# A change to a kernel

A Trainium2 kernel in raw Bass. Each change is traced through the code before it is run; then its result is given, and at the end why.

## The inputs

From the reference program:

~~~python
D_MODEL = 2048
BATCH = 1
SEQ = 256
DEPTH = 1
DEC_BATCH = 8
DEC_SEQ = 1
PAST_LEN = 2048
PAGE_SIZE = 128
N_META = 16
S5_WIDTH = D_MODEL // 2
S5_GROUP_CH = 16
S5_GROUPS = S5_WIDTH // S5_GROUP_CH
S5_STATE = 64
HG_WIDTH = D_MODEL - S5_WIDTH
HG_HEAD_DIM = 128
HG_HEADS = HG_WIDTH // HG_HEAD_DIM
HG_CHUNK = 64
IN_WIDTH = S5_WIDTH + 4 * HG_WIDTH
N_EXPERT_GROUPS = 4
EXPERTS_PER_GROUP = 8
N_EXPERTS = N_EXPERT_GROUPS * EXPERTS_PER_GROUP
EXPERT_TOP_K = 2
EXPERT_HIDDEN = D_MODEL // 4
EPS = 1e-6
kernel_name = "hymba_s5_hgrn2_hmoe_step"
~~~

The reference program's inputs, by name, type and shape:

~~~text
x_prompt: float32 [1, 256, 2048]
x_sample: float32 [8, 1, 2048]
state_s5_re: float32 [1, 8, 64, 64]
state_s5_im: float32 [1, 8, 64, 64]
state_hgrn: float32 [1, 8, 8, 128, 128]
meta_tokens: float32 [16, 2048]
norm_mix: float32 [1, 2048]
w_in: float32 [1, 2048, 5120]
s5_A_re: float32 [1, 64, 64]
s5_A_im: float32 [1, 64, 64]
s5_log_step: float32 [1, 64]
s5_B_re: float32 [1, 64, 64, 16]
s5_B_im: float32 [1, 64, 64, 16]
s5_C_re: float32 [1, 64, 16, 64]
s5_C_im: float32 [1, 64, 16, 64]
s5_D: float32 [1, 1024]
s5_w_glu: float32 [1, 1024, 1024]
s5_b_glu: float32 [1, 1024]
s5_out_gain: float32 [1, 1024]
hg_lb_logits: float32 [2, 1024]
hg_out_gain: float32 [1, 1024]
w_out: float32 [1, 2048, 2048]
norm_ffn: float32 [1, 2048]
w_coarse: float32 [1, 2048, 4]
b_coarse: float32 [1, 4]
w_fine: float32 [1, 2048, 32]
b_fine: float32 [1, 32]
w_gate: float32 [1, 32, 2048, 512]
w_up: float32 [1, 32, 2048, 512]
w_down: float32 [1, 32, 512, 2048]
norm_final: float32 [2048]
~~~

## The kernel

This version passes the check below. Parts that the changes do not touch are left out, as marked.

~~~python
import math
from contextlib import ExitStack
import concourse.bass as bass
from concourse import mybir
F32 = mybir.dt.float32
I32 = mybir.dt.int32
U32 = mybir.dt.uint32
U8 = mybir.dt.uint8
ALU = mybir.AluOpType
ACT = mybir.ActivationFunctionType
AX = mybir.AxisListType
P = 128
EPS = 1e-6
MAGIC = 1.5 * 2.0 ** 23
TWO_PI_HI = 6.28125
TWO_PI_LO = 2 * math.pi - TWO_PI_HI
PI_BELOW = 3.1415925
BIG = 1024.0
LOWEST = -3.0e38
class Chain:
    def __init__(self, eng, sem):
        self.eng, self.sem, self.n = eng, sem, 0
    def add(self, ins):
        ins.then_inc(self.sem, 1)
        self.n += 1
    def settle(self):
        self.eng.wait_ge(self.sem, self.n)
    def link(self, ins):
        self.add(ins)
        self.settle()
def hymba_step(nc, t):
    SEQ, D = t["x_prompt"].shape[1:]
    NS = t["x_sample"].shape[0]
    NM = t["meta_tokens"].shape[0]
    TP = NM + SEQ
    T = TP + NS
    TT = [P, P, T - 2 * P]
    KD = D // P
    G5, P5, C5 = t["s5_B_re"].shape[1:]
    W5 = G5 * C5
    N5 = W5 // P
    NJ = G5 * P5 // P
    HG = t["hg_out_gain"].shape[1]
    NH = HG // P
    NE, _, FH = t["w_gate"].shape[1:]
    NG = t["w_coarse"].shape[2]
    EG = NE // NG
    KF = FH // P
    CB = 256
    CAP = 64
    ROUNDS = -(-T // CAP)
    LAST = TP - 2 * P
    assert D == 2 * W5 == 2 * HG and NE % 2 == 0 and T <= 3 * P and NS == NH and TT[2] == LAST + NS
    ctx = ExitStack()
    with ctx:
        def sb(name, shape, dt=F32):
            return ctx.enter_context(nc.sbuf_tensor(name, shape, dt))
        def sem(name):
            return ctx.enter_context(nc.semaphore(name))
        SLOT = KD * CB
        ring = sb("ring", [P, 6, SLOT])
        AR_N = 5 * N5 * T + KD * T + 2 * 33 * NJ + 8536
        arena = sb("arena", [P, AR_N])
        ident = sb("ident", [P, P])
        ones = sb("ones", [P, P])
        upper = sb("upper", [P, P])
        vecs = sb("vecs", [P, 80])
        sc5 = sb("sc5", [P, 6, NJ])
        masks = sb("masks", [P, 8, P], U8)
        eps_col = sb("eps_col", [P, 1])
        token_stats = sb("token_stats", [P, 8])
        lb, one_minus_lb, lb_tmp = sb("lb", [P, NH]), sb("one_minus_lb", [P, NH]), sb("lb_tmp", [P, 3, NH])
        parity = sb("parity", [P, 3])
        fs, ks = (sb(n, [P, NH, NS]) for n in ("f_samples", "k_samples"))
        chunk_decay = [sb(f"chunk_decay{i}", [P, 2]) for i in range(2)]
        class Carver:
            def __init__(self, base, at):
                self.base, self.at = base, at
            def __call__(self, *shape):
                n = math.prod(shape)
                v = self.base[:, self.at:self.at + n]
                self.at += n
                if len(shape) > 1:
                    names = "abcd"[:len(shape)]
                    v = v.rearrange(f"p ({' '.join(names)}) -> p {' '.join(names)}",
                                    **{n_: s for n_, s in zip(names, shape)})
                return v
        upair = ring[:, 4:6, :].rearrange("p a n -> p (a n)")
        c = Carver(arena, 0)
        uT, gT = c(N5, T), c(NH, T)
        gT_at, x1_at = N5 * T, c.at
        qT, GT, kT = c(NH, T), c(NH, T), c(NH, T)
# ... lines 93 to 101 left out
        NHST = 3
# ... lines 103 to 110 left out
        rms5 = c(T)
        assert c.at <= AR_N
        LV = [64, 32, 16, 8, 4, 2, 1]
        LW = [TP if b <= 8 else 2 * P for b in LV]
        LO = [sum(LW[:i]) for i in range(len(LV))]
        c = Carver(arena, rest_at)
        QK = [c(sum(LW)), c(sum(LW))]
# ... lines 118 to 124 left out
        fin_rows, o_rows = c(2, 3, P), c(2, P)
# ... lines 126 to 132 left out
        BT, CT = [c(N5, P), c(N5, P)], [c(N5, P), c(N5, P)]
# ... lines 134 to 136 left out
        sgT = c(N5, T)
# ... lines 138 to 177 left out
        PL = c(3, NE + 1, 3)
# ... lines 179 to 186 left out
        PB = [ctx.enter_context(nc.psum_tensor(f"bank{i}", [P, 512], F32)) for i in range(8)]
        xn_dram = nc.dram_tensor("xn_rows", [T, D], F32, kind="Internal").ap()
        v_dram = nc.dram_tensor("v_samples", [NS, HG], F32, kind="Internal").ap()
        y_dram = nc.dram_tensor("expert_rows", [2 * T, D], F32, kind="Internal").ap()
        V_MIX, V_FFN, V_D, V_BGLU, V_G5, V_LB0, V_LB1, V_GH = 0, KD, 32, 40, 48, 56, 64, 72
        def sems(names):
            return [sem(n) for n in names.split()]
        x_loaded, vec_loaded, s5_loaded, wr_loaded = sems("x_loaded vec_loaded s5_loaded wr_loaded")
# ... lines 195 to 201 left out
        proj_done, proj_read, v_summed, g_done, g_read, silu_done = sems(
            "proj_done proj_read v_summed g_done g_read silu_done")
        bu_done, bu_read, turn_ready, turn_used = sems("bu_done bu_read turn_ready turn_used")
        h_ready, h_used, y_done, y5_ready, fin_copied = sems("h_ready h_used y_done y5_ready fin_copied")
        gelu_done, k_ready, lnf_done, G_ready = sems("gelu_done k_ready lnf_done G_ready")
        diff_ready, exp_ready, qk_ready, att_done, att_read = sems("diff_ready exp_ready qk_ready att_done att_read")
        kgt_done, kgt_copied, st_done, st_ready, o_done, o_copied = sems("kgt_done kgt_copied st_done st_ready o_done o_copied")
# ... lines 209 to 212 left out
        os_copied, os_turned, samp_copied = sems("os_copied os_turned samp_copied")
        glu_done, glu_read, y5g_ready, sq_ready, ss_done, rt_ready, yT_ready = sems(
            "glu_done glu_read y5g_ready sq_ready ss_done rt_ready yT_ready")
        fin_t, fin_read, fin_stored = sems("fin_t fin_read fin_stored")
        x_again, out_done, x1_ready = sems("x_again out_done x1_ready")
        r_rms, r_rstd, xn2_ready, xn2_stored, xt2_done, xt2_copied = sems(
            "r_rms r_rstd xn2_ready xn2_stored xt2_done xt2_copied")
        logit_done, sm_in, sm_exp, route_ready, rank_done, lists_ready = sems(
            "logit_done sm_in sm_exp route_ready rank_done lists_ready")
        oh_ready, list_done, idx_ready, tr_done, xgT_ready, wait_carried = sems(
            "oh_ready list_done idx_ready tr_done xgT_ready wait_carried")
        gathered, scattered = ([sem(f"{n}{i}") for i in range(2)] for n in ("gathered", "scattered"))
# ... lines 225 to 229 left out
        PART_AT = {"u": 0, "q": W5, "f": W5 + HG, "v": W5 + 2 * HG, "g": W5 + 3 * HG}
        NB = W5 // CB
        STEPS = [(part, m) for part in "ufqv" for m in range(NB)]
        NW, NO = len(STEPS), D // CB
        PRE_SLOTS = 4
        HEAD_BLOCKS = [("g", 0, 2), ("glu", 0, 4), ("g", 1, 4), ("g", 2, 6), ("glu", 1, 8), ("g", 3, 8)]
        G_BLOCK = [NW + i for i, blk in enumerate(HEAD_BLOCKS) if blk[0] == "g"]
        GLU_BLOCK = [NW + i for i, blk in enumerate(HEAD_BLOCKS) if blk[0] == "glu"]
        OUT_AT = NW + len(HEAD_BLOCKS)
        NPRE = OUT_AT + NO
        FILLS = [len(range(s, NPRE, PRE_SLOTS)) for s in range(4)] + [0, 0]
        MOE_SLOT = (2, 3, 0, 1)
        EIGHTHS = 8
# ... lines 243 to 246 left out
        STEP_OF = {j: n for (n, _), j in S5_TILES.items()}
        assert len(S5_TILES) == NJ
        PARAMETERS_AT = [(NB - 2, 0), (NB - 1, 0), (NB - 1, 4)]
        def half_tiles(n, b):
            per_half = EIGHTHS if STEPS[n][0] == "v" else EIGHTHS // 2
            return [S5_TILES[n, q] for q in range(b * per_half, min((b + 1) * per_half, EIGHTHS)) if (n, q) in S5_TILES]
        CHUNKS = ((0, P), (P, P), (2 * P, LAST))
        F_TILE = min(j for j in range(NJ) if STEPS[STEP_OF[j]][0] == "q") + 1
        LN_STEP = STEP_OF[F_TILE + NH - 1] + 1
        G_TILE = NJ - NH
        assert STEP_OF[G_TILE] > LN_STEP
        def token_rows(tile):
            meta, prompt, sample = t["meta_tokens"], t["x_prompt"][0], t["x_sample"][:, 0]
            if tile == 0:
                return [(0, meta), (NM, prompt[0:P - NM])]
            if tile == 1:
                return [(0, prompt[P - NM:2 * P - NM])]
            return [(0, prompt[2 * P - NM:SEQ]), (LAST, sample)]
        def slot(s, k):
            return ring[:, s, :].rearrange("p (k n) -> p k n", k=k)
        def run_rounds(eng, one_round):
            one_round(0)
            eng.wait_ge(lists_ready, 1)
            extra = eng.value_load(extra_i[0:1, 0:1], min_val=0, max_val=ROUNDS - 1)
            with eng.If(extra > 0):
                with eng.Fori(0, extra) as r:
                    one_round(r + 1)
        def is_first(R):
            return isinstance(R, int)
# ... lines 276 to 278 left out
            def load_gate_up(e, q):
                w = t["w_gate"] if q % 2 == 0 else t["w_up"]
                half = D // 2
                src = w[0][bass.ds(e, 1), (q // 2) * half:(q // 2 + 1) * half, :]
                sp.dma_start(slot(MOE_SLOT[q], KD // 2), src.rearrange("a (k p) n -> p (a k) n", p=P)) \
                    .then_inc(slot_loaded[MOE_SLOT[q]], 16)
            def load_down(e, s):
                half = FH // 2
                src = t["w_down"][0][bass.ds(e, 1), (s - 4) * half:(s - 3) * half, :]
                sp.dma_start(slot(s, KF // 2), src.rearrange("a (k p) n -> p (a k) n", p=P)) \
                    .then_inc(slot_loaded[s], 16)
# ... lines 290 to 315 left out
            def load_S0(b):
                if b >= 3:
                    sp.wait_ge(os_done, b - 2)
                    sp.wait_ge(S0_stored[b % 3], 16 * (b // 3))
                else:
                    sp.wait_ge(y5_ready, N5)
                    sp.wait_ge(v_summed, NB)
                sp.dma_start(S0[b % 3], t["state_hgrn"][0, b].rearrange("h k v -> k h v")).then_inc(S0_loaded[b % 3], 16)
            def spread_v(b):
                if b:
                    sp.wait_ge(S1_ready, b)
                sp.dma_start(vk, v_dram[b:b + 1, :].broadcast_to([P, HG])).then_inc(v_spread, 16)
# ... lines 328 to 360 left out
            def round_loads(R):
                with sp.Fori(1 if is_first(R) else 0, NE) as e:
                    x = e + R * NE
                    for q in range(4):
                        sp.wait_ge(gate_up_done, x * 2 + (q // 2 - 1))
                        load_gate_up(e, q)
                    for s in (4, 5):
                        sp.wait_ge(down_done, x * 2 + (s - 5))
                        load_down(e, s)
# ... lines 370 to 395 left out
        def _(act):
# ... lines 397 to 413 left out
            def token_rms(src, scratch, signal):
                for tile in range(3):
                    n = TT[tile]
                    step.link(nc.scalar.activation(scratch[0:n, :], src[0:n, tile, :], ACT.Square,
                                                   accum_out=token_stats[0:n, tile:tile + 1]))
                for tile in range(3):
                    n = TT[tile]
                    s = token_stats[0:n, tile:tile + 1]
                    nc.scalar.activation(s, s, ACT.Sqrt, bias=eps_col[0:n, :], scale=1.0 / D).then_inc(signal, 1)
# ... lines 423 to 454 left out
            def keep_last(j):
                act.wait_ge(h_ready, j + 1)
                nc.scalar.activation(fin[:, :, :, j], Hst[j % NHST][:, :, TP - 1:T], ACT.Copy).then_inc(fin_copied, 1)
# ... lines 458 to 474 left out
            keep_last(NJ - 1)
            act.wait_ge(y5_ready, N5)
            nc.scalar.activation(uT, uT, ACT.Gelu_apprx_tanh).then_inc(gelu_done, 1)
            def keep_g(i):
                act.wait_ge(g_done, i + 1)
                nc.scalar.activation(gT[:, i, :], PB[2][:, 0:T], ACT.Copy).then_inc(g_read, 1)
            def exponents(h):
                b = h % 2
                act.wait_ge(G_ready, h + 1)
                act.wait_ge(diff_ready, h + 1)
                nc.scalar.activation(QK[b], QK[b], ACT.Exp)
                if h >= 2:
                    act.wait_ge(o_done, h - 1)
                    act.wait_ge(st_ready, 3 * (h - 1))
                nc.scalar.activation(qG[b], GT[:, h, 0:TP], ACT.Exp)
                nc.scalar.activation(chunk_decay[b][:, :], GT[:, h, 2 * P - 1:TP:LAST], ACT.Exp)
                for c0, n in CHUNKS:
                    ins = nc.scalar.activation(kG[b][:, c0:c0 + n], GT[:, h, c0:c0 + n], ACT.Exp,
                                               bias=GT[:, h, c0 + n - 1:c0 + n], scale=-1.0)
                ins.then_inc(exp_ready, 1)
# ... lines 495 to 497 left out
            for h in range(NH):
                b = h % 2
                act.wait_ge(glu_done, h + 1)
                nc.scalar.activation(sgT[:, h, :], PB[2][:, 0:T], ACT.Sigmoid,
                                     bias=vecs[:, V_BGLU + h:V_BGLU + h + 1]).then_inc(glu_read, 1)
                act.wait_ge(kgt_done, h + 1)
                nc.scalar.activation(kGt[b][:, 0:2, :], PB[7][:, 0:2 * P].rearrange("p (a n) -> p a n", a=2), ACT.Copy)
                nc.scalar.activation(kGt[b][0:LAST, 2, :], PB[7][0:LAST, 2 * P:3 * P], ACT.Copy).then_inc(kgt_copied, 1)
                if h + 1 < NH:
                    exponents(h + 1)
                    keep_g(h + 1)
                act.wait_ge(o_done, h + 1)
                nc.scalar.activation(kT[:, h, 0:TP], PB[6][:, 0:TP], ACT.Copy).then_inc(o_copied, 1)
            act.wait_ge(g_read, NH)
            nc.scalar.activation(gT, gT, ACT.Silu).then_inc(silu_done, 1)
            act.wait_ge(y5g_ready, 1)
            nc.scalar.activation(sgT, uT, ACT.Square).then_inc(sq_ready, 1)
            act.wait_ge(samp_copied, 4)
            act.wait_ge(o_copied, NH)
            nc.scalar.activation(qT, kT, ACT.Square).then_inc(sq_ready, 1)
            act.wait_ge(ss_done, 1)
            nc.scalar.activation(rms5, PB[3][:, 0:T], ACT.Sqrt, bias=eps_col[:, :], scale=1.0 / W5).then_inc(rt_ready, 1)
            for h in range(NH):
                act.wait_ge(ss_done, h + 2)
                nc.scalar.activation(GT[:, h, :], PB[4 + h % 2][:, 0:T], ACT.Sqrt, bias=eps_col[:, :],
                                     scale=1.0 / P).then_inc(rt_ready, 1)
            for z in range(2):
                act.wait_ge(fin_t, z + 1)
                nc.scalar.activation(fin_rows[0:3 * NJ, z, :, :], PB[z][0:3 * NJ, 0:3 * P].rearrange("p (a n) -> p a n", a=3),
                                     ACT.Copy).then_inc(fin_read, 1)
            act.wait_ge(fin_read, 2)
            for z, (pn, sn) in enumerate((("s5_re_prompt", "s5_re_sample"), ("s5_im_prompt", "s5_im_sample"))):
                act.dma_start(t[pn][0, 0].rearrange("(j g) p -> j (g p)", g=2), fin_rows[0:NJ, z, 0, :]).then_inc(fin_stored, 16)
                rows = t[sn][0].rearrange("b (j g) p -> (b j) (g p)", g=2)
                act.dma_start(rows[0:2 * NJ], fin_rows[NJ:3 * NJ, z, 0, :]).then_inc(fin_stored, 16)
                act.dma_start(rows[2 * NJ:5 * NJ], fin_rows[0:3 * NJ, z, 1, :]).then_inc(fin_stored, 16)
                act.dma_start(rows[5 * NJ:8 * NJ], fin_rows[0:3 * NJ, z, 2, :]).then_inc(fin_stored, 16)
            act.wait_ge(fin_stored, 16 * 8)
            act.wait_ge(x1_ready, 2 * NO)
            act.wait_ge(S0_stored[2], 16 * len(range(2, NS, 3)))
            token_rms(x1, yout[0], r_rms)
            act.wait_ge(r_rstd, 1)
            for tile in range(3):
                n = TT[tile]
                nc.scalar.activation(xn_rows[0:n, tile, :], x1[0:n, tile, :], ACT.Copy,
                                     scale=token_stats[0:n, 3 + tile:4 + tile]).then_inc(xn2_ready, 1)
                act.wait_ge(xn2_ready, tile + 1)
                act.dma_start(xn_dram[tile * P:tile * P + n, :], xn_rows[0:n, tile, :]).then_inc(xn2_stored, 16)
# ... lines 546 to 548 left out
            nc.scalar.activation(dv, dv, ACT.Exp).then_inc(sm_exp, 1)
            nc.scalar.activation(chunk_decay[0][:, :], chunk_decay[0][:, :], ACT.Copy).then_inc(rows_ready, 1)
            def round_act(R):
                with act.Fori(0, NE // 2) as i:
# ... lines 553 to 572 left out
        def _(pool):
            def made(ins):
                ins.then_inc(pool_consts, 1)
# ... lines 576 to 590 left out
            for j in range(NJ):
                b = j % 2
                if j >= 2:
                    pool.wait_ge(turn_used, j - 1)
                A = [turn_table[:, z, j, 16:33].unsqueeze(2).broadcast_to([P, 17, 16]) for z in range(2)]
                B = [turn_table[:, z, j, 0:16].unsqueeze(1).broadcast_to([P, 17, 16]) for z in range(2)]
                def out(x, z):
                    return x[:, z].rearrange("p (a b) -> p a b", b=16)
# ... lines 599 to 605 left out
                step.add(pool.tensor_tensor(turn[b][:, 1], t1[:, 1], t2[:, 1], ALU.add))
                step.settle()
                pool.engine_nop().then_inc(turn_ready, 1)
            pool.wait_ge(y5_ready, N5)
            for h in range(NH):
                b = h % 2
                pool.wait_ge(G_ready, h + 1)
                if h >= 2:
                    pool.wait_ge(att_done, 8 * (h - 1))
                for l, B in enumerate(LV):
# ... lines 616 to 628 left out
            def gather(g, p):
                pool.wait_ge(idx_ready, g + 1)
                pool.sem_inc(wait_carried, 1)
                pool.indirect_dma_start(out=xg[p][0:CAP, :], out_offset=None, in_=xn_dram,
                                        in_offset=bass.IndirectOffsetOnAxis(ap=idx_tok[p][:, 0:1], axis=0),
                                        bounds_check=last_token, oob_is_err=False).then_inc(gathered[p], 16)
# ... lines 635 to 656 left out
        def _(pe):
# ... lines 658 to 674 left out
            def last_tile(bank, lhs, w):
                for k in range(KD):
                    at = 32 * (k % 4)
                    ins = pe.matmul(bank[at:at + TT[2], 0:CB], lhs[k][:, 2 * P:T], w[:, k, :], start=(k < 4), stop=(k >= KD - 4),
                                    tile_position=(0, at))
                return ins
# ... lines 681 to 708 left out
            def bu(j):
                i, a = j // 4, j % 4
                rows = slice(32 * a, 32 * a + 32)
                if j % 4 == 0:
                    pe.wait_ge(proj_read, i + 1)
                if j >= 1:
                    pe.wait_ge(bu_read, j)
                else:
                    pe.wait_ge(mat_copied, 8)
                for z in range(2):
                    ins = pe.matmul(PB[4 + z][:, 0:T], BT[z][rows, i, :], uT[rows, i, :], start=True, stop=True)
                ins.then_inc(bu_done, 1)
            def y_of(j):
                i, a = j // 4, j % 4
                pe.wait_ge(h_ready, j + 1)
                if a == 0 and i >= 1:
                    pe.wait_ge(y5_ready, i)
                for z in range(2):
                    ins = pe.matmul(PB[6][32 * a:32 * a + 32, 0:T], CT[z][:, i, 32 * a:32 * a + 32], Hst[j % NHST][:, z, :],
                                    start=(z == 0), stop=(z == 1))
                ins.then_inc(h_used, 1)
# ... lines 730 to 755 left out
                def between(q):
                    if (n, q) in PARAMETERS_AT:
                        parameters(PARAMETERS_AT.index((n, q)))
                    if (n, q) in S5_TILES:
                        j = S5_TILES[n, q]
                        bu(j)
                        if j >= 2:
                            y_of(j - 2)
                project(n, between)
            y_of(NJ - 2)
            def project_g(i, ks):
                n = G_BLOCK[i // 2]
                s = n % PRE_SLOTS
                if ks[0] == 0:
                    pe.wait_ge(slot_loaded[s], 16 * (n // PRE_SLOTS + 1))
                    if i >= 1:
                        pe.wait_ge(glu_read, i)
                for k in ks:
                    ins = pe.matmul(PB[2][:, 0:T], slot(s, KD)[:, k, (i % 2) * P:(i % 2 + 1) * P], xnT[:, k, :],
                                    start=(k == 0), stop=(k == KD - 1))
                if ks[-1] == KD - 1:
                    ins.then_inc(g_done, 1)
            pe.wait_ge(proj_read, 2 * NW)
            project_g(0, range(KD))
            y_of(NJ - 1)
            pe.wait_ge(y5_ready, N5)
            pe.wait_ge(v_summed, NB)
            for h in range(NH):
                b = h % 2
                cols = slice(h * P, (h + 1) * P)
                pe.wait_ge(gelu_done, 1)
                pe.wait_ge(g_read, h + 1)
                n = GLU_BLOCK[h // 4]
                s = n % PRE_SLOTS
# ... lines 790 to 795 left out
                if h >= 1:
                    pe.wait_ge(kgt_copied, h)
                for q, (c0, n_) in enumerate(CHUNKS):
                    ins = pe.transpose(PB[7][0:n_, q * P:(q + 1) * P], kG[b][:, c0:c0 + n_], ident[:, :])
# ... lines 800 to 811 left out
                    ins.then_inc(att_done, 1)
                    if h + 1 < NH:
                        project_g(h + 1, (2 * l, 2 * l + 1))
                pe.wait_ge(kgt_copied, h + 1)
                if h >= 1:
                    pe.wait_ge(st_ready, 3 * h)
                for q, (c0, n_) in enumerate(CHUNKS):
                    ins = pe.matmul(PB[3][:, q * P:(q + 1) * P], kGt[b][0:n_, q, :], v_tok[0:n_, q, cols], start=True, stop=True)
                ins.then_inc(st_done, 1)
                pe.wait_ge(att_read, 8 * (h + 1))
                pe.wait_ge(st_ready, 3 * h + 2)
                if h >= 1:
                    pe.wait_ge(o_copied, h)
                for q, (c0, n_) in enumerate(CHUNKS):
                    if q:
                        pe.matmul(PB[6][:, c0:c0 + n_], Sst[b][:, q - 1, :], qG[b][:, c0:c0 + n_], start=True, stop=False)
                    ins = pe.matmul(PB[6][:, c0:c0 + n_], v_tok[0:n_, q, cols], att[b][0:n_, c0:c0 + n_],
                                    start=(q == 0), stop=True)
                ins.then_inc(o_done, 1)
                pe.wait_ge(S1_ready, h + 1)
                for half in range(2):
                    for a in range(4):
                        ins = pe.matmul(PB[half][32 * a:32 * a + NS, 0:P], q_own[:, 4 * half + a, h, :],
                                        S0[h % 3][:, 4 * half + a, :], start=(h == 0), stop=(h == NS - 1),
                                        tile_position=(0, 32 * a))
                ins.then_inc(os_done, 1)
            pe.wait_ge(os_copied, 1)
            pe.wait_ge(o_copied, NH)
            for hd in range(NH):
                half, a = hd // 4, hd % 4
                rows = slice(32 * a, 32 * a + NS)
                ins = pe.transpose(PB[4 + a][:, half * NS:(half + 1) * NS], o_rows[rows, half, :], ident[rows, rows])
            ins.then_inc(os_turned, 1)
            for z in range(2):
                flat = fin[:, z].rearrange("p a b -> p (a b)")
                for a in range(3):
                    ins = pe.transpose(PB[z][0:3 * NJ, a * P:(a + 1) * P], flat[:, a * 3 * NJ:(a + 1) * 3 * NJ], ident[:, :])
                ins.then_inc(fin_t, 1)
            pe.wait_ge(sq_ready, 1)
            for i in range(N5):
                ins = pe.matmul(PB[3][:, 0:T], ones[:, :], sgT[:, i, :], start=(i == 0), stop=(i == N5 - 1))
            ins.then_inc(ss_done, 1)
            pe.wait_ge(sq_ready, 2)
            for h in range(NH):
                if h >= 2:
                    pe.wait_ge(rt_ready, h)
                pe.matmul(PB[4 + h % 2][:, 0:T], ones[:, :], qT[:, h, :], start=True, stop=True).then_inc(ss_done, 1)
            yT = [uT[:, k] for k in range(N5)] + [gT[:, k] for k in range(NH)]
            pe.wait_ge(yT_ready, 1)
            pe.wait_ge(fin_read, 2)
            for o in range(NO):
                n = OUT_AT + o
                s = n % PRE_SLOTS
                pe.wait_ge(slot_loaded[s], 16 * (n // PRE_SLOTS + 1))
                for b in range(2):
# ... lines 867 to 869 left out
                    if b == 0:
                        for tile in range(2):
                            for k in range(KD):
                                if unit == tile == 0 and k == N5:
                                    pe.wait_ge(yT_ready, 2)
                                ins = pe.matmul(PB[unit % 4][:, tile * CB:(tile + 1) * CB], yT[k][:, tile * P:(tile + 1) * P],
                                                slot(s, KD)[:, k, :], start=(k == 0), stop=(k == KD - 1))
# ... lines 877 to 897 left out
            def list_of(g, e):
                pe.wait_ge(oh_ready, g + 1)
                for tile in range(3):
                    ins = pe.matmul(PB[7][0:CAP, 0:3], oh[:, tile, :], PL[:, tile, bass.ds(e, 1), :].rearrange("p a b -> p (a b)"),
                                    start=(tile == 0), stop=(tile == 2))
                ins.then_inc(list_done, 1)
            def turn_64(out, rows, waits):
                eye = ident[0:CAP, 0:CAP]
                return pe.matmul(out, rows, eye, start=True, stop=True) if waits else pe.transpose(out, rows, eye)
            def transpose_rows(p):
                for k in range(KD):
                    ins = turn_64(PB[4 + k // 8][:, (k % 8) * CAP:(k % 8 + 1) * CAP], xg[p][0:CAP, k * P:(k + 1) * P], k == 0)
                ins.then_inc(tr_done, 1)
            def round_pe(R):
# ... lines 912 to 919 left out
                with pe.Fori(0, NE // 2) as i:
                    for b in range(2):
# ... lines 922 to 947 left out
                        for half in range(2):
                            pe.wait_ge(slot_loaded[4 + half], x * 16 + 16)
                            for k in range(KF // 2):
                                f = half * (KF // 2) + k
# ... lines 952 to 959 left out
        def _(dve):
            step = Chain(dve, dve_step)
            TS, TTo, STT = nc.vector.tensor_scalar, nc.vector.tensor_tensor, nc.vector.scalar_tensor_tensor
            nc.vector.memset(ones[:, :], 1.0)
            nc.vector.memset(eps_col[:, :], EPS).then_inc(dve_consts, 1)
            def token_rstd(rms, count, dst=3):
                dve.wait_ge(rms, count)
                step.add(nc.vector.reciprocal(token_stats[:, dst:dst + 2], token_stats[:, 0:2]))
                step.link(nc.vector.reciprocal(token_stats[0:TT[2], dst + 2:dst + 3], token_stats[0:TT[2], 2:3]))
# ... lines 969 to 973 left out
            dve.wait_ge(vec_t, 1)
            nc.vector.tensor_copy(vecs[:, :], PB[7][:, 0:80]).then_inc(vec_copied, 1)
            dve.wait_ge(vec_copied, 1)
            def copy_transposed(dst, gain, done, copied):
                for tile in range(3):
                    n = TT[tile]
                    for q in range(KD // 4):
                        unit = tile * (KD // 4) + q
                        dve.wait_ge(done, unit + 1)
                        TTo(dst[:, 4 * q:4 * q + 4, tile * P:tile * P + n],
                            PB[unit % 4][:, :].rearrange("p (a n) -> p a n", a=4)[:, :, 0:n],
                            vecs[:, gain + 4 * q:gain + 4 * q + 4].unsqueeze(2).broadcast_to([P, 4, n]), ALU.mult) \
                            .then_inc(copied, 1)
            copy_transposed(xnT, V_MIX, xt_done, xt_copied)
            step.link(TTo(lb_tmp[:, 2, :], vecs[:, V_LB0:V_LB0 + 8], vecs[:, V_LB1:V_LB1 + 8], ALU.max))
            TTo(lb_tmp[:, 0, :], vecs[:, V_LB0:V_LB0 + 8], lb_tmp[:, 2, :], ALU.subtract)
            TTo(lb_tmp[:, 1, :], vecs[:, V_LB1:V_LB1 + 8], lb_tmp[:, 2, :], ALU.subtract).then_inc(lb_in, 1)
            R = [r5[0:NJ, q, :] for q in range(12)]
            two = [r.rearrange("p (a b) -> p a b", a=2) for r in R]
# ... lines 993 to 1096 left out
            def make_k(h):
                dve.wait_ge(proj_read, 4 * NB)
                step.link(TS(GT[:, h, :], GT[:, h, :], one_minus_lb[:, h:h + 1], lb[:, h:h + 1], ALU.mult, ALU.add))
                step.add(nc.vector.tensor_copy(fs[:, h, :], GT[:, h, TP:T]))
                TS(kT[:, h, :], GT[:, h, :], -1.0, 1.0, ALU.mult, ALU.add).then_inc(k_ready, 1)
            def sum_ln_f(h):
                dve.wait_ge(lnf_done, 1)
                for c0, n in CHUNKS:
                    ins = nc.vector.tensor_tensor_scan(GT[:, h, c0:c0 + n], ones[:, 0:1].broadcast_to([P, n]),
                                                       GT[:, h, c0:c0 + n], 0.0, ALU.mult, ALU.add)
                ins.then_inc(G_ready, 1)
            def add_v_parts(n):
                m = STEPS[n][1]
                dve.wait_ge(proj_read, 2 * n + 2)
                v = v_part[0:TT[2]]
                step.link(TTo(v[:, 0:2, :], v[:, 0:2, :], v[:, 2:4, :], ALU.add))
                TTo(v_tok[0:TT[2], 2, m * CB:(m + 1) * CB], v[:, 0, :], v[:, 1, :], ALU.add).then_inc(v_summed, 1)
            for j in range(NJ):
# ... lines 1115 to 1123 left out
                if j >= 1:
                    dve.wait_ge(h_ready, j)
                step.add(TTo(M1[:, 0], re[:, 0:TP], cos, ALU.mult))
                step.add(TTo(M1[:, 1], im[:, 0:TP], cos, ALU.mult))
                step.add(TTo(M2[:, 0], im[:, 0:TP], sin, ALU.mult))
                step.add(TTo(M2[:, 1], re[:, 0:TP], sin, ALU.mult))
                step.add(TTo(hst[:, 0, TP:T], re[:, TP:T], Zs[:, 0, :, j], ALU.add))
                TTo(hst[:, 1, TP:T], im[:, TP:T], Zs[:, 1, :, j], ALU.add).then_inc(bu_read, 1)
                step.settle()
                step.add(TTo(Wt[:, 0], M1[:, 0], M2[:, 0], ALU.add))
# ... lines 1134 to 1142 left out
                step.settle()
                TTo(hst[:, 0, 0:TP], M1[:, 0], M2[:, 0], ALU.subtract).then_inc(turn_used, 1)
                TTo(hst[:, 1, 0:TP], M1[:, 1], M2[:, 1], ALU.add).then_inc(h_ready, 1)
                for i in ((j - 5) // 4,) if j % 4 == 1 and j > 1 else (N5 - 1,) if j == NJ - 1 else ():
                    dve.wait_ge(h_used, 4 * i + 4)
                    STT(uT[:, i, :], uT[:, i, :], vecs[:, V_D + i:V_D + i + 1], PB[6][:, 0:T], ALU.mult, ALU.add) \
                        .then_inc(y5_ready, 1)
                if F_TILE <= j < F_TILE + NH:
                    make_k(j - F_TILE)
# ... lines 1152 to 1154 left out
                if STEPS[n][0] == "v" and STEP_OF[j - 1] == n:
                    add_v_parts(n)
            add_v_parts(NW - 1)
            step.add(nc.vector.tensor_copy(ks[:, :, :], kT[:, :, TP:T]))
            dve.wait_ge(y5_ready, N5)
            dve.wait_ge(v_summed, NB)
            step.link(nc.vector.memset(q_own, 0.0))
# ... lines 1162 to 1164 left out
            for b in range(2):
                step.add(nc.vector.memset(att[b], 0.0))
            step.settle()
            for h in range(NH):
                b = h % 2
                dve.wait_ge(exp_ready, h + 1)
                for l, B in enumerate(LV):
# ... lines 1172 to 1175 left out
                TTo(qG[b], qG[b], qT[:, h, 0:TP], ALU.mult)
                TTo(kG[b], kG[b], kT[:, h, 0:TP], ALU.mult).then_inc(qk_ready, 1)
                dve.wait_ge(v_spread, 16 * (h + 1))
                step.add(TTo(vk, vk, ks[:, :, h:h + 1].broadcast_to([P, NH, P]), ALU.mult))
# ... lines 1180 to 1192 left out
                        ins = nc.vector.copy_predicated(att[b][0:LAST, 2 * P:TP], masks[0:LAST, l, 0:LAST],
                                                        bank[0:LAST, 2 * P:TP])
                    ins.then_inc(att_read, 1)
                dve.wait_ge(st_done, h + 1)
                if h >= 2:
                    dve.wait_ge(st_stored[b], 16 * (h // 2))
                for q in range(3):
# ... lines 1200 to 1202 left out
                    else:
                        dve.wait_ge(st_ready, 3 * h + q)
                        ins = STT(Sst[b][:, q, :], Sst[b][:, q - 1, :], chunk_decay[b][:, q - 1:q], part, ALU.mult, ALU.add)
                    ins.then_inc(st_ready, 1)
            dve.wait_ge(os_done, NS)
            for half in range(2):
                for a in range(4):
                    rows = slice(32 * a, 32 * a + NS)
                    ins = nc.vector.tensor_copy(o_rows[rows, half, :], PB[half][rows, 0:P])
                    if 4 * half + a == NH - 1:
                        ins.then_inc(os_copied, 1)
                    else:
                        step.add(ins)
            dve.wait_ge(glu_read, NH)
            TTo(uT, uT, sgT, ALU.mult).then_inc(y5g_ready, 1)
            dve.wait_ge(os_turned, 1)
            for a in range(4):
                nc.vector.tensor_copy(kT[:, a::4, TP:T], PB[4 + a][:, 0:2 * NS].rearrange("p (h b) -> p h b", h=2)) \
                    .then_inc(samp_copied, 1)
            dve.wait_ge(rt_ready, 1)
            step.link(nc.vector.reciprocal(rms5, rms5))
            for i in range(N5):
                ins = STT(uT[:, i, :], uT[:, i, :], vecs[:, V_G5 + i:V_G5 + i + 1], rms5, ALU.mult, ALU.mult)
            ins.then_inc(yT_ready, 1)
            dve.wait_ge(rt_ready, 1 + NH)
            step.link(nc.vector.reciprocal(GT, GT))
            for h in range(NH):
                step.add(STT(kT[:, h, :], kT[:, h, :], vecs[:, V_GH + h:V_GH + h + 1], GT[:, h, :], ALU.mult, ALU.mult))
            step.settle()
            dve.wait_ge(silu_done, 1)
            TTo(gT, gT, kT, ALU.mult).then_inc(yT_ready, 1)
            dve.wait_ge(x_again, 16 * 5)
            for o in range(NO):
                for b in range(2):
# ... lines 1237 to 1248 left out
            step.add(nc.vector.reciprocal(token_stats[:, 3:5], token_stats[:, 0:2]))
            nc.vector.reciprocal(token_stats[0:TT[2], 5:6], token_stats[0:TT[2], 2:3]).then_inc(r_rstd, 1)
            copy_transposed(xn2T, V_FFN, xt2_done, xt2_copied)
            step.add(nc.vector.memset(lg, 0.0))
# ... lines 1253 to 1256 left out
            NL = NG + NE
# ... lines 1258 to 1325 left out
            def places(e):
                TTo(oh[:, :, :], rankm[:, :, bass.ds(e, 1)].broadcast_to([P, 3, CAP]),
                    slotid.unsqueeze(1).broadcast_to([P, 3, CAP]), ALU.is_equal).then_inc(oh_ready, 1)
            def indices(g, p):
                dve.wait_ge(list_done, g + 1)
                TS(idx_tok[p][:, :], PB[7][0:CAP, 0:1], BIG, None, ALU.add)
                TS(idx_dst[p][:, :], PB[7][0:CAP, 1:2], BIG, None, ALU.add)
                nc.vector.tensor_copy(gcol[p][:, :], PB[7][0:CAP, 2:3]).then_inc(idx_ready, 1)
            def rows_in(g, p):
                dve.wait_ge(tr_done, g + 2)
                for q in range(2):
                    ins = TTo(xgT[p][:, 8 * q:8 * q + 8, :], PB[4 + q][:, :].rearrange("p (a n) -> p a n", a=8),
                              vecs[:, V_FFN + 8 * q:V_FFN + 8 * q + 8].unsqueeze(2).broadcast_to([P, 8, CAP]), ALU.mult)
                ins.then_inc(xgT_ready, 1)
# ... lines 1340 to 1376 left out
_INS = ['x_prompt', 'x_sample', 'state_s5_re', 'state_s5_im', 'state_hgrn', 'meta_tokens', 'norm_mix', 'w_in',
# ... lines 1378 to 1380 left out
_OUTS = ['y_prompt', 'y_sample', 's5_re_prompt', 's5_im_prompt', 'hgrn_prompt', 's5_re_sample', 's5_im_sample',
         'hgrn_sample']
def kernel(**inputs):
# ... lines 1384 to 1389 left out
    for name in _INS:
        a = _np.ascontiguousarray(inputs[name])
        arrays[f"in_{name}_dram"] = a
        args[name] = nc.dram_tensor(f"in_{name}_dram", a.shape, _mybir.dt.from_np(a.dtype), kind="ExternalInput").ap()
# ... lines 1394 to 1398 left out
    for name, shape in zip(_OUTS, shapes):
        args[name] = nc.dram_tensor(f"out_{name}_dram", shape, _mybir.dt.float32, kind="ExternalOutput").ap()
# ... lines 1401 to 1404 left out
~~~

## The check

Each version is built for the chip and then run in the instruction-level simulator with its race detector on. The run must end, and the outputs must be finite and agree with the reference within bounds. A version can fail by a data race, a semaphore race, a deadlock, NaN or inf, wrong values, a read of memory that it has not written, or a refusal by the build. The simulator fills memory that was never written with NaN and refuses most reads of bytes that still belong to an earlier tile. The race detector takes semaphore waits and drains, with what follows from them, as order. Queue order serves between TensorE's matmuls and transposes, except in the row-tile case below; on another engine it does not order a compute instruction's write after an earlier compute instruction's read, whatever the distance. It also counts as data races, when nothing orders them, two engines on one PSUM bank and 32-partition quadrant, reads included; two matmuls from different row tiles of one tiling mode into one bank and quadrant; and two Pool instructions in which different Q7 cores both read or both write the same 16 partitions, the cores being counted from each operand's start partition. A wait on an engine's compute instruction covers its earlier compute instructions. Most reads of SBUF or PSUM bytes last written under another tensor's name are refused, padding included.

## Change 1, to the kernel above

~~~diff
--- before.py
+++ after.py
@@ -72,6 +72,7 @@
         lb, one_minus_lb, lb_tmp = sb("lb", [P, NH]), sb("one_minus_lb", [P, NH]), sb("lb_tmp", [P, 3, NH])
         parity = sb("parity", [P, 3])
         fs, ks = (sb(n, [P, NH, NS]) for n in ("f_samples", "k_samples"))
+        one_of_eight = sb("one_of_eight", [P, 2 * NH - 1])
         chunk_decay = [sb(f"chunk_decay{i}", [P, 2]) for i in range(2)]
         class Carver:
             def __init__(self, base, at):
@@ -213,6 +214,7 @@
         os_copied, os_turned, samp_copied = sems("os_copied os_turned samp_copied")
         glu_done, glu_read, y5g_ready, sq_ready, ss_done, rt_ready, yT_ready = sems(
             "glu_done glu_read y5g_ready sq_ready ss_done rt_ready yT_ready")
+        banks_clear, rstd_ready, spread_done, spread_read = sems("banks_clear rstd_ready spread_done spread_read")
         fin_t, fin_read, fin_stored = sems("fin_t fin_read fin_stored")
         x_again, out_done, x1_ready = sems("x_again out_done x1_ready")
         r_rms, r_rstd, xn2_ready, xn2_stored, xt2_done, xt2_copied = sems(
@@ -506,20 +508,22 @@
                 if h + 1 < NH:
                     exponents(h + 1)
                     keep_g(h + 1)
+                else:
+                    act.wait_ge(g_read, NH)
+                    nc.scalar.activation(gT, gT, ACT.Silu).then_inc(silu_done, 1)
+                    for i in range(N5):
+                        act.wait_ge(y5g_ready, i + 1)
+                        nc.scalar.activation(sgT[:, i, :], uT[:, i, :], ACT.Square).then_inc(sq_ready, 1)
+                    act.wait_ge(ss_done, 1)
+                    nc.scalar.activation(rms5, PB[2][:, 0:T], ACT.Sqrt, bias=eps_col[:, :], scale=1.0 / W5).then_inc(rt_ready, 1)
                 act.wait_ge(o_done, h + 1)
-                nc.scalar.activation(kT[:, h, 0:TP], PB[6][:, 0:TP], ACT.Copy).then_inc(o_copied, 1)
-            act.wait_ge(g_read, NH)
-            nc.scalar.activation(gT, gT, ACT.Silu).then_inc(silu_done, 1)
-            act.wait_ge(y5g_ready, 1)
-            nc.scalar.activation(sgT, uT, ACT.Square).then_inc(sq_ready, 1)
+                nc.scalar.activation(kT[:, h, 0:TP], PB[6][:, 0:TP], ACT.Copy)
+                nc.scalar.activation(qT[:, h, 0:TP], PB[6][:, 0:TP], ACT.Square).then_inc(o_copied, 1)
             act.wait_ge(samp_copied, 4)
-            act.wait_ge(o_copied, NH)
-            nc.scalar.activation(qT, kT, ACT.Square).then_inc(sq_ready, 1)
-            act.wait_ge(ss_done, 1)
-            nc.scalar.activation(rms5, PB[3][:, 0:T], ACT.Sqrt, bias=eps_col[:, :], scale=1.0 / W5).then_inc(rt_ready, 1)
-            for h in range(NH):
-                act.wait_ge(ss_done, h + 2)
-                nc.scalar.activation(GT[:, h, :], PB[4 + h % 2][:, 0:T], ACT.Sqrt, bias=eps_col[:, :],
+            nc.scalar.activation(qT[:, :, TP:T], kT[:, :, TP:T], ACT.Square).then_inc(sq_ready, 1)
+            for at, bank, n, count in ((0, PB[7], TP, 2), (TP, PB[0], NS, 3)):
+                act.wait_ge(ss_done, count)
+                nc.scalar.activation(GT[0:NH, 0, at:at + n], bank[0:NH, 0:n], ACT.Sqrt, bias=eps_col[0:NH, :],
                                      scale=1.0 / P).then_inc(rt_ready, 1)
             for z in range(2):
                 act.wait_ge(fin_t, z + 1)
@@ -606,9 +610,11 @@
                 step.add(pool.tensor_tensor(turn[b][:, 1], t1[:, 1], t2[:, 1], ALU.add))
                 step.settle()
                 pool.engine_nop().then_inc(turn_ready, 1)
-            pool.wait_ge(y5_ready, N5)
+            pool.wait_ge(turn_used, NJ)
             for h in range(NH):
                 b = h % 2
+                if h == 1:
+                    pool.wait_ge(h_ready, NJ)
                 pool.wait_ge(G_ready, h + 1)
                 if h >= 2:
                     pool.wait_ge(att_done, 8 * (h - 1))
@@ -775,9 +781,23 @@
                                     start=(k == 0), stop=(k == KD - 1))
                 if ks[-1] == KD - 1:
                     ins.then_inc(g_done, 1)
+            def sum_y5(i):
+                pe.wait_ge(sq_ready, i + 1)
+                ins = pe.matmul(PB[2][:, 0:T], ones[:, :], sgT[:, i, :], start=(i == 0), stop=(i == N5 - 1))
+                if i == N5 - 1:
+                    ins.then_inc(ss_done, 1)
+            def sum_head(h):
+                pe.wait_ge(o_copied, h + 1)
+                pe.wait_ge(kgt_copied, NH)
+                ins = pe.matmul(PB[7][0:NH, 0:TP], one_of_eight[:, NH - 1 - h:2 * NH - 1 - h], qT[:, h, 0:TP],
+                                start=(h == 0), stop=(h == NH - 1))
+                if h == NH - 1:
+                    ins.then_inc(ss_done, 1)
+            pe.wait_ge(proj_read, 2 * NW - 1)
+            project_g(0, range(4))
+            y_of(NJ - 1)
+            project_g(0, range(4, KD))
             pe.wait_ge(proj_read, 2 * NW)
-            project_g(0, range(KD))
-            y_of(NJ - 1)
             pe.wait_ge(y5_ready, N5)
             pe.wait_ge(v_summed, NB)
             for h in range(NH):
@@ -812,6 +832,13 @@
                     ins.then_inc(att_done, 1)
                     if h + 1 < NH:
                         project_g(h + 1, (2 * l, 2 * l + 1))
+                    else:
+                        if l >= 1:
+                            sum_y5(l - 1)
+                        if l < NH - 1:
+                            sum_head(l)
+                if h == NH - 1:
+                    sum_y5(N5 - 1)
                 pe.wait_ge(kgt_copied, h + 1)
                 if h >= 1:
                     pe.wait_ge(st_ready, 3 * h)
@@ -829,33 +856,39 @@
                                     start=(q == 0), stop=True)
                 ins.then_inc(o_done, 1)
                 pe.wait_ge(S1_ready, h + 1)
+                pe.wait_ge(banks_clear, 1)
                 for half in range(2):
                     for a in range(4):
                         ins = pe.matmul(PB[half][32 * a:32 * a + NS, 0:P], q_own[:, 4 * half + a, h, :],
                                         S0[h % 3][:, 4 * half + a, :], start=(h == 0), stop=(h == NS - 1),
                                         tile_position=(0, 32 * a))
                 ins.then_inc(os_done, 1)
+            sum_head(NH - 1)
             pe.wait_ge(os_copied, 1)
             pe.wait_ge(o_copied, NH)
             for hd in range(NH):
                 half, a = hd // 4, hd % 4
                 rows = slice(32 * a, 32 * a + NS)
-                ins = pe.transpose(PB[4 + a][:, half * NS:(half + 1) * NS], o_rows[rows, half, :], ident[rows, rows])
+                at = half * NS if a < 3 else 3 * P + half * NS
+                ins = pe.transpose(PB[4 + a][:, at:at + NS], o_rows[rows, half, :], ident[rows, rows])
             ins.then_inc(os_turned, 1)
             for z in range(2):
                 flat = fin[:, z].rearrange("p a b -> p (a b)")
                 for a in range(3):
                     ins = pe.transpose(PB[z][0:3 * NJ, a * P:(a + 1) * P], flat[:, a * 3 * NJ:(a + 1) * 3 * NJ], ident[:, :])
                 ins.then_inc(fin_t, 1)
-            pe.wait_ge(sq_ready, 1)
-            for i in range(N5):
-                ins = pe.matmul(PB[3][:, 0:T], ones[:, :], sgT[:, i, :], start=(i == 0), stop=(i == N5 - 1))
+            pe.wait_ge(sq_ready, N5 + 1)
+            pe.wait_ge(fin_read, 1)
+            for h in range(NH):
+                ins = pe.matmul(PB[0][0:NH, 0:NS], one_of_eight[:, NH - 1 - h:2 * NH - 1 - h], qT[:, h, TP:T],
+                                start=(h == 0), stop=(h == NH - 1))
             ins.then_inc(ss_done, 1)
-            pe.wait_ge(sq_ready, 2)
+            pe.wait_ge(rstd_ready, 1)
             for h in range(NH):
-                if h >= 2:
-                    pe.wait_ge(rt_ready, h)
-                pe.matmul(PB[4 + h % 2][:, 0:T], ones[:, :], qT[:, h, :], start=True, stop=True).then_inc(ss_done, 1)
+                if h >= 4:
+                    pe.wait_ge(spread_read, h - 3)
+                pe.matmul(PB[4 + h % 4][:, 0:T], ident[0:NH, h:h + 1].broadcast_to([NH, P]), GT[0:NH, 0, :],
+                          start=True, stop=True).then_inc(spread_done, 1)
             yT = [uT[:, k] for k in range(N5)] + [gT[:, k] for k in range(NH)]
             pe.wait_ge(yT_ready, 1)
             pe.wait_ge(fin_read, 2)
@@ -961,6 +994,7 @@
             step = Chain(dve, dve_step)
             TS, TTo, STT = nc.vector.tensor_scalar, nc.vector.tensor_tensor, nc.vector.scalar_tensor_tensor
             nc.vector.memset(ones[:, :], 1.0)
+            nc.vector.memset(one_of_eight[:, :], 0.0)
             nc.vector.memset(eps_col[:, :], EPS).then_inc(dve_consts, 1)
             def token_rstd(rms, count, dst=3):
                 dve.wait_ge(rms, count)
@@ -985,6 +1019,7 @@
                             vecs[:, gain + 4 * q:gain + 4 * q + 4].unsqueeze(2).broadcast_to([P, 4, n]), ALU.mult) \
                             .then_inc(copied, 1)
             copy_transposed(xnT, V_MIX, xt_done, xt_copied)
+            nc.vector.memset(one_of_eight[:, NH - 1:NH], 1.0)
             step.link(TTo(lb_tmp[:, 2, :], vecs[:, V_LB0:V_LB0 + 8], vecs[:, V_LB1:V_LB1 + 8], ALU.max))
             TTo(lb_tmp[:, 0, :], vecs[:, V_LB0:V_LB0 + 8], lb_tmp[:, 2, :], ALU.subtract)
             TTo(lb_tmp[:, 1, :], vecs[:, V_LB1:V_LB1 + 8], lb_tmp[:, 2, :], ALU.subtract).then_inc(lb_in, 1)
@@ -1155,6 +1190,9 @@
                 if STEPS[n][0] == "v" and STEP_OF[j - 1] == n:
                     add_v_parts(n)
             add_v_parts(NW - 1)
+            dve.wait_ge(proj_read, 2 * NW)
+            step.add(nc.vector.memset(PB[0][:, 0:P], 0.0))
+            nc.vector.memset(PB[1][:, 0:P], 0.0).then_inc(banks_clear, 1)
             step.add(nc.vector.tensor_copy(ks[:, :, :], kT[:, :, TP:T]))
             dve.wait_ge(y5_ready, N5)
             dve.wait_ge(v_summed, NB)
@@ -1165,6 +1203,9 @@
             for b in range(2):
                 step.add(nc.vector.memset(att[b], 0.0))
             step.settle()
+            def gate_o(h):
+                dve.wait_ge(o_copied, h + 1)
+                step.add(STT(gT[:, h, 0:TP], kT[:, h, 0:TP], vecs[:, V_GH + h:V_GH + h + 1], gT[:, h, 0:TP], ALU.mult, ALU.mult))
             for h in range(NH):
                 b = h % 2
                 dve.wait_ge(exp_ready, h + 1)
@@ -1193,6 +1234,12 @@
                         ins = nc.vector.copy_predicated(att[b][0:LAST, 2 * P:TP], masks[0:LAST, l, 0:LAST],
                                                         bank[0:LAST, 2 * P:TP])
                     ins.then_inc(att_read, 1)
+                    if h == NH - 1:
+                        dve.wait_ge(glu_read, NH)
+                        TTo(uT[:, l, :], uT[:, l, :], sgT[:, l, :], ALU.mult).then_inc(y5g_ready, 1)
+                        dve.wait_ge(silu_done, 1)
+                        if l < NH - 1:
+                            gate_o(l)
                 dve.wait_ge(st_done, h + 1)
                 if h >= 2:
                     dve.wait_ge(st_stored[b], 16 * (h // 2))
@@ -1205,32 +1252,34 @@
                         ins = STT(Sst[b][:, q, :], Sst[b][:, q - 1, :], chunk_decay[b][:, q - 1:q], part, ALU.mult, ALU.add)
                     ins.then_inc(st_ready, 1)
             dve.wait_ge(os_done, NS)
-            for half in range(2):
-                for a in range(4):
-                    rows = slice(32 * a, 32 * a + NS)
-                    ins = nc.vector.tensor_copy(o_rows[rows, half, :], PB[half][rows, 0:P])
-                    if 4 * half + a == NH - 1:
-                        ins.then_inc(os_copied, 1)
-                    else:
-                        step.add(ins)
-            dve.wait_ge(glu_read, NH)
-            TTo(uT, uT, sgT, ALU.mult).then_inc(y5g_ready, 1)
+            step.add(nc.vector.tensor_copy(o_rows[:, 0, :], PB[0][:, 0:P]))
+            nc.vector.tensor_copy(o_rows[:, 1, :], PB[1][:, 0:P]).then_inc(os_copied, 1)
+            gate_o(NH - 1)
             dve.wait_ge(os_turned, 1)
             for a in range(4):
-                nc.vector.tensor_copy(kT[:, a::4, TP:T], PB[4 + a][:, 0:2 * NS].rearrange("p (h b) -> p h b", h=2)) \
+                at = 0 if a < 3 else 3 * P
+                nc.vector.tensor_copy(kT[:, a::4, TP:T], PB[4 + a][:, at:at + 2 * NS].rearrange("p (h b) -> p h b", h=2)) \
                     .then_inc(samp_copied, 1)
+            step.add(TTo(gT[:, :, TP:T], gT[:, :, TP:T], vecs[:, V_GH:V_GH + NH].unsqueeze(2).broadcast_to([P, NH, NS]), ALU.mult))
+            dve.wait_ge(samp_copied, 4)
+            step.settle()
+            step.add(TTo(gT[:, :, TP:T], gT[:, :, TP:T], kT[:, :, TP:T], ALU.mult))
             dve.wait_ge(rt_ready, 1)
-            step.link(nc.vector.reciprocal(rms5, rms5))
+            step.add(nc.vector.reciprocal(rms5, rms5))
+            dve.wait_ge(rt_ready, 3)
+            nc.vector.reciprocal(GT[0:NH, 0, :], GT[0:NH, 0, :]).then_inc(rstd_ready, 1)
+            step.settle()
+            def norm_head(h):
+                dve.wait_ge(spread_done, h + 1)
+                return TTo(gT[:, h, :], gT[:, h, :], PB[4 + h % 4][:, 0:T], ALU.mult)
             for i in range(N5):
                 ins = STT(uT[:, i, :], uT[:, i, :], vecs[:, V_G5 + i:V_G5 + i + 1], rms5, ALU.mult, ALU.mult)
             ins.then_inc(yT_ready, 1)
-            dve.wait_ge(rt_ready, 1 + NH)
-            step.link(nc.vector.reciprocal(GT, GT))
-            for h in range(NH):
-                step.add(STT(kT[:, h, :], kT[:, h, :], vecs[:, V_GH + h:V_GH + h + 1], GT[:, h, :], ALU.mult, ALU.mult))
-            step.settle()
-            dve.wait_ge(silu_done, 1)
-            TTo(gT, gT, kT, ALU.mult).then_inc(yT_ready, 1)
+            for h in range(4):
+                norm_head(h).then_inc(spread_read, 1)
+            for h in range(4, NH):
+                ins = norm_head(h)
+            ins.then_inc(yT_ready, 1)
             dve.wait_ge(x_again, 16 * 5)
             for o in range(NO):
                 for b in range(2):
~~~

### Trace

1. The diff, hunk by hunk.
   - New SBUF tensor `one_of_eight`, [128, 15].
   - New semaphores `banks_clear`, `rstd_ready`, `spread_done`, `spread_read`.
   - ACT: Silu, the y5 squares and the `rms5` Sqrt move into the trip h = 7. Each head's square goes from PB[6] to `qT`. After `samp_copied`, one sample square, then two Sqrts from PB[7] and PB[0] into `GT[0:8, 0]`.
   - Pool: the wait before the head loop becomes `turn_used` NJ, with `h_ready` NJ at h = 1.
   - PE: `sum_y5` into PB[2], `sum_head` into PB[7]; `project_g(0)` is split around `y_of(NJ - 1)`.
   - PE: both new sums enter the last head's level loop. `banks_clear` is awaited before the sample outputs. `sum_head(7)` follows; transposes for a = 3 go to column 384. The sample sum goes to PB[0] and the spread to PB[4..7].
   - DVE: two memsets of `one_of_eight`, memsets of PB[0] and PB[1], `gate_o`, y5 products per level, whole-bank `o_rows` copies, and a new normalisation tail.

2. `one_of_eight`. Is the 1.0 column ordered after the zero memset? Both are DVE writes. Between them stands `dve.wait_ge(vec_copied, 1)`, on a DVE copy later than the zero memset, and a wait covers earlier instructions. For PE, `step.link` after the 1.0 memset covers it, and PE's later waits on DVE results carry that on. For head h the slice 7-h : 15-h has its 1 at column h, so row h of the output receives head h: h = 0 takes 7:15, h = 3 takes 4:12, h = 7 takes 0:8. Correct.

3. Level loop of the last head. Can PE, DVE and ACT block each other there? At l = 0 PE issues `att_done`, then `sum_head(0)` waits `o_copied` 1 and `kgt_copied` 8. ACT makes the latter in trip h = 7 before its new branch. At l = 1 PE waits `sq_ready` 1, needing `y5g_ready` 1, which DVE gives after level 0's `att_read`. That rests on level 0's `att_done`, already issued. A middle trip, l = 4, waits `sq_ready` 4 on DVE level 3. After the loop `sum_y5(7)` waits `sq_ready` 8, from DVE level 7. `gate_o(l)` needs `o_copied` l+1 ≤ 7, already given by trips 0 to 6. ACT then waits `ss_done` 1, which `sum_y5(7)` supplies before PE reaches the output matmuls. No cycle in this part.

4. Are PB[2], `sgT` and `uT` free for this? `sq_ready` follows `y5g_ready`, which follows `glu_read` 8, so ACT has left PB[2], and PE has finished reading `uT` for GLU. No `project_g` runs at h = 7. `sum_y5(0)` has `start=True`, so it clears the bank's written-bits, and the later seven add. PB[2] holds.

5. `qT[:, h, 0:TP]` is overwritten by the ACT square. DVE's product into `qG[b]` reads it before `qk_ready`, and ACT waits `o_done` h+1, which comes after those products were used. `o_copied` sits on the Square, so it covers the preceding Copy of `kT`. `gate_o` and `sum_head` therefore read finished data.

6. PB[7] with the displaced transposes. `sum_head(7)` ends the sum in columns 0:272; the transposes for a = 3 use 384:400. They may clear bits in the bank, but not data, and that sum is complete. DVE reads 384:400 before `samp_copied` 4. ACT reads columns 0:272 only after waiting `samp_copied` 4, so the two reads do not meet in the bank.

7. PB[0] and PB[1]: DVE memsets columns 0:128 after `proj_read` 2·NW, then `banks_clear`, which PE awaits. The whole 128-row copies to `o_rows` thereby read written bytes. The first memset is covered by the increment on the second.

8. Semaphore `ss_done`. Its increments now are: `sum_y5(7)` gives 1, `sum_head(7)` gives 2, and the sample sum gives 3. ACT's loop is `for at, bank, n, count in ((0, PB[7], TP, 2), (TP, PB[0], NS, 3))`, with `act.wait_ge(ss_done, count)` in each trip. The counts match. What must PE pass before it can issue the third?

9. PE's lines there, in order: after `os_turned`, six transposes give `fin_t` 1 and 2. Then `pe.wait_ge(sq_ready, N5 + 1)`, which is 9: eight y5 squares plus the sample square, and the latter is issued before ACT's Sqrt loop. That is satisfied. Next is `pe.wait_ge(fin_read, 1)`, then the eight matmuls into PB[0], and `ins.then_inc(ss_done, 1)` for the value 3.

10. Who increments `fin_read`? The printed line is ACT's `nc.scalar.activation(fin_rows[0:3 * NJ, z, :, :], PB[z]..., ACT.Copy).then_inc(fin_read, 1)`, in `for z in range(2)`. In the diff's context that loop stands directly after the new Sqrt loop. Each engine runs its own instruction stream, and the Trainium skill's architecture page says streams meet only through semaphores. ACT's wait on `ss_done` 3 stops its stream before the `fin_rows` copies.

11. Values at that point. ACT: `ss_done` is 2, the first Sqrt is done, and the second trip waits for 3. PE: `fin_t` is 2, `sq_ready` is 9, `fin_read` is 0, and PE waits for 1. ACT's value 3 comes only from PE beyond that wait; PE's value 1 comes only from ACT beyond its wait. Could a left-out line raise `fin_read`? ACT's later `act.wait_ge(fin_read, 2)` matches exactly the two printed increments, and no other printed line adds to it. In the removed code PE's `ss_done` sums had no `fin_read` wait, so ACT could finish its Sqrts first; the new wait closes the circle.

12. Remaining places. DVE stops at `rt_ready` 3, because ACT has given only 1 and 2. `rstd_ready` never comes, so the spread into PB[4..7] is never reached. Its four-bank rotation would have been guarded by `spread_read` h-3. `GT[0:8, 0]` being overwritten follows `ss_done` 2, long after head 0's exponents were consumed.

13. Pool's earlier start writes `QK` after `turn_used` NJ; the placement of `QK` against the scan buffers depends partly on left-out lines, so an overlap is neither shown nor excluded. The same holds for the banks of the last projection unit beside `project_g(0, range(4))`.

14. Weighing. The open overlaps in step 13 are only possible. The cycle between ACT's `ss_done` 3 and PE's `fin_read` 1 holds on every schedule and is independent of data. The forecast is a deadlock: the run does not end, with ACT, PE and DVE waiting.

Verdict before the run: it deadlocks (chance of passing: 3 in 100).

### Result

The version deadlocked.

~~~text
DeadlockException: Deadlock detected!
simulate(): machine quiescent with 55 timeline(s) still parked — deadlock:
  core 0 I-1345: parked on SemWait { wait: SyncWait { sync_type: semaphore, id: 201, ant_name: Some("xn2_stored"), wait_mode: sem_ge_imm, wait_value: Some(48), wait_reg: None }, receive_overhead_ns: 8 }
  core 0 I-176: parked on SemWait { wait: SyncWait { sync_type: semaphore, id: 187, ant_name: Some("yT_ready"), wait_mode: sem_ge_imm, wait_value: Some(2), wait_reg: None }, receive_overhead_ns: 0 }
  core 0 I-3168: parked on SemWait { wait: SyncWait { sync_type: semaphore, id: 193, ant_name: Some("fin_read"), wait_mode: sem_ge_imm, wait_value: Some(1), wait_reg: None }, receive_overhead_ns: 29 }
[cut]
~~~

## Trying a fix

Steps 9 to 11 found it. The message's `fin_read` 1 is PE's wait before the sample sum; ACT's `ss_done` wait for 3 is not in the part shown. The waits for `yT_ready` 2 and `xn2_stored` 48 are downstream. Copying `fin_rows` before both Sqrts breaks the circle.

~~~diff
--- before.py
+++ after.py
@@ -522,12 +522,12 @@
             act.wait_ge(samp_copied, 4)
             nc.scalar.activation(qT[:, :, TP:T], kT[:, :, TP:T], ACT.Square).then_inc(sq_ready, 1)
+            for z in range(2):
+                act.wait_ge(fin_t, z + 1)
+                nc.scalar.activation(fin_rows[0:3 * NJ, z, :, :], PB[z][0:3 * NJ, 0:3 * P].rearrange("p (a n) -> p a n", a=3),
+                                     ACT.Copy).then_inc(fin_read, 1)
             for at, bank, n, count in ((0, PB[7], TP, 2), (TP, PB[0], NS, 3)):
                 act.wait_ge(ss_done, count)
                 nc.scalar.activation(GT[0:NH, 0, at:at + n], bank[0:NH, 0:n], ACT.Sqrt, bias=eps_col[0:NH, :],
                                      scale=1.0 / P).then_inc(rt_ready, 1)
-            for z in range(2):
-                act.wait_ge(fin_t, z + 1)
-                nc.scalar.activation(fin_rows[0:3 * NJ, z, :, :], PB[z][0:3 * NJ, 0:3 * P].rearrange("p (a n) -> p a n", a=3),
-                                     ACT.Copy).then_inc(fin_read, 1)
             act.wait_ge(fin_read, 2)
             for z, (pn, sn) in enumerate((("s5_re_prompt", "s5_re_sample"), ("s5_im_prompt", "s5_im_sample"))):
~~~

PE gives `fin_t` 1 and 2 without needing a Sqrt, so ACT can copy PB[0] and PB[1], and `fin_read` 1 lets PE form `ss_done` 3. PB[0] is still read before the sample sum replaces it, and all counts stay. The risks are faults the deadlock hid: the tail's spread into PB[4..7], or an overlap of `QK` or `fin_rows` resting on left-out lines. The printed waits cover the banks, so a pass is likely. Chance of passing: 82 in 100.

The patched version passed the check.

In the patched code ACT copies both `fin_rows` halves and then takes both Sqrts, and the run ends with outputs within bounds; it was not run on a chip. The patch cures the circle and keeps every part of change 1. It gives up one freedom: the PB[7] Sqrt, which needs `samp_copied` 4 and `ss_done` 2 but no `fin_t`, now also stands behind `fin_t` 2. Moving only the PB[0] Sqrt behind the copies would also break the circle.

## Why change 1 failed

The rule comes from the code: an increment that stands behind a blocked wait on its own stream cannot arrive while that wait is blocked, so if the wait itself depends on that increment, neither comes. PB[0] needed the new wait because the `fin` transposes fill its columns 0:384 and ACT still has to read them. Before the change the sums went to PB[3], PB[4] and PB[5], and PE's first `fin_read` wait came after all of them.

A chip would hang too: the Trainium skill on debugging hangs lists unsatisfiable semaphore waits as a cause. That is not run.

The trace in hindsight. The forecast was right. Steps 9 to 11 decided it, and they hold. Recounted for the failing version: `sq_ready` reaches 9, `ss_done` stops at 2, and `rt_ready` stops at 2.

Step 13 left two doubts resting partly on left-out lines: Pool's earlier start on `QK`, and `project_g(0, range(4))` beside the last projection. The patched version touches neither and passed the check, so both are settled for the simulator only.

To carry over. When a change adds a wait, for instance for the last reader of a reused PSUM bank, check whether the stream that is to give the increment first waits, directly or through other streams, for something that comes only after the new wait.
